# Even-layer MoBA heads: softmax weights normalised before their transposes, and the attention output produced directly in transposed layout

A Trainium2 kernel in raw Bass, reviewed for correctness before it was run.

## The reference

~~~python
import math
import jax
import jax.numpy as jnp
from jax import lax
import numpy as np
D_MODEL = 2048
BATCH = 1
SEQ = 256
DEPTH = 2
ROPE_THETA = 10000.0
RMS_EPS = 1e-6
DIFF_SUBLN_EPS = 1e-5
A_HEAD_DIM = 128
A_HEADS = D_MODEL // 256
A_WIDTH = A_HEADS * A_HEAD_DIM
MOBA_BLOCK = 256
MOBA_TOPK = 3
MOBA_Q_CHUNK = 64
B_HEAD_DIM = 128
B_HEADS = D_MODEL // 512
B_WIDTH = 2 * B_HEADS * B_HEAD_DIM
DENSE_Q_BLOCK = 128
EVEN_IN = 3 * A_WIDTH + 3 * B_WIDTH
EVEN_OUT = A_WIDTH + B_WIDTH
C_HEAD_DIM = 64
C_Q_HEADS = D_MODEL // C_HEAD_DIM
C_KV_HEADS = C_Q_HEADS // 8
C_WINDOW = 128
C_Q_WIDTH = C_Q_HEADS * C_HEAD_DIM
C_KV_WIDTH = C_KV_HEADS * C_HEAD_DIM
ODD_IN = C_Q_WIDTH + 2 * C_KV_WIDTH
FFN_HIDDEN = -(-8 * D_MODEL // (3 * 256)) * 256
N_EVEN = (DEPTH + 1) // 2
N_ODD = DEPTH // 2
N_MOD = 6
kernel_name = "hybrid_moba_diff_swa_adaln_trunk"
def rms_norm(x, w=None, eps=RMS_EPS):
    xf = x.astype(jnp.float32)
    y = xf * lax.rsqrt(jnp.mean(xf * xf, axis=-1, keepdims=True) + eps)
    if w is not None:
        y = y * w.astype(jnp.float32)
    return y.astype(x.dtype)
def rope_tables(seq, dim):
    pos = jnp.arange(seq, dtype=jnp.float32)
    inv_freq = ROPE_THETA ** (-jnp.arange(0, dim, 2, dtype=jnp.float32) / dim)
    ang = pos[:, None] * inv_freq[None, :]
    return jnp.cos(ang), jnp.sin(ang)
def apply_rope(x, cos, sin):
    xf = x.astype(jnp.float32)
    half = xf.shape[-1] // 2
    x1, x2 = xf[..., :half], xf[..., half:]
    out = jnp.concatenate([x1 * cos - x2 * sin, x2 * cos + x1 * sin], axis=-1)
    return out.astype(x.dtype)
def split_heads(t, n_heads, head_dim):
    bsz, seq, _ = t.shape
    return t.reshape(bsz, seq, n_heads, head_dim).transpose(0, 2, 1, 3)
def merge_heads(t):
    bsz, nh, seq, dh = t.shape
    return t.transpose(0, 2, 1, 3).reshape(bsz, seq, nh * dh)
def lambda_init_fn(layer):
    return 0.8 - 0.6 * math.exp(-0.3 * layer)
def moba_attention(q, k, v):
    bsz, nh, seq, dh = q.shape
    nb = -(-seq // MOBA_BLOCK)
    padded = nb * MOBA_BLOCK
    if padded != seq:
        pad = ((0, 0), (0, 0), (0, padded - seq), (0, 0))
        q, k, v = jnp.pad(q, pad), jnp.pad(k, pad), jnp.pad(v, pad)
    topk = min(MOBA_TOPK, nb)
    n_chunks = padded // MOBA_Q_CHUNK
    scale = dh ** -0.5
    kb = k.reshape(bsz, nh, nb, MOBA_BLOCK, dh)
    vb = v.reshape(bsz, nh, nb, MOBA_BLOCK, dh)
    k_mean = jnp.mean(kb.astype(jnp.float32), axis=3)
    q_chunks = jnp.moveaxis(q.reshape(bsz, nh, n_chunks, MOBA_Q_CHUNK, dh), 2, 0)
    b_idx = jnp.arange(bsz)[:, None, None, None]
    h_idx = jnp.arange(nh)[None, :, None, None]
    blk_ids = jnp.arange(nb)
    q_offs = jnp.arange(MOBA_Q_CHUNK)
    k_offs = jnp.arange(MOBA_BLOCK)
    def one_chunk(args):
        qi, ci = args
        q_pos = ci * MOBA_Q_CHUNK + q_offs
        own = (ci * MOBA_Q_CHUNK) // MOBA_BLOCK
        gate = jnp.einsum('bhqd,bhnd->bhqn', qi.astype(jnp.float32), k_mean)
        gate = jnp.where(blk_ids < own, gate, -jnp.inf)
        _, sel = lax.top_k(gate, topk)
        sel_valid = sel < own
        k_sel = kb[b_idx, h_idx, sel]
        v_sel = vb[b_idx, h_idx, sel]
        s_sel = jnp.einsum('bhqd,bhqjkd->bhqjk', qi, k_sel).astype(jnp.float32) * scale
        s_sel = jnp.where(sel_valid[..., None], s_sel, -jnp.inf)
        k_own = lax.dynamic_index_in_dim(kb, own, axis=2, keepdims=False)
        v_own = lax.dynamic_index_in_dim(vb, own, axis=2, keepdims=False)
        s_own = jnp.einsum('bhqd,bhkd->bhqk', qi, k_own).astype(jnp.float32) * scale
        k_pos = own * MOBA_BLOCK + k_offs
        s_own = jnp.where(k_pos[None, :] <= q_pos[:, None], s_own, -jnp.inf)
        logits = jnp.concatenate(
            [s_sel.reshape(bsz, nh, MOBA_Q_CHUNK, topk * MOBA_BLOCK), s_own], axis=-1)
        p = jax.nn.softmax(logits, axis=-1).astype(v.dtype)
        p_sel = p[..., :topk * MOBA_BLOCK].reshape(bsz, nh, MOBA_Q_CHUNK, topk, MOBA_BLOCK)
        p_own = p[..., topk * MOBA_BLOCK:]
        return (jnp.einsum('bhqjk,bhqjkd->bhqd', p_sel, v_sel)
                + jnp.einsum('bhqk,bhkd->bhqd', p_own, v_own))
    out = lax.map(one_chunk, (q_chunks, jnp.arange(n_chunks)))
    out = jnp.moveaxis(out, 0, 2).reshape(bsz, nh, padded, dh)
    return out[:, :, :seq]
def diff_attention(q, k, v, lam):
    bsz, n2, seq, dh = q.shape
    nh = n2 // 2
    n_blocks = seq // DENSE_Q_BLOCK
    scale = dh ** -0.5
    k_pos = jnp.arange(seq)
    q_offs = jnp.arange(DENSE_Q_BLOCK)
    q_blocks = jnp.moveaxis(q.reshape(bsz, n2, n_blocks, DENSE_Q_BLOCK, dh), 2, 0)
    def one_block(args):
        qi, bi = args
        q_pos = bi * DENSE_Q_BLOCK + q_offs
        s = jnp.einsum('bhqd,bhkd->bhqk', qi, k).astype(jnp.float32) * scale
        s = jnp.where(k_pos[None, :] <= q_pos[:, None], s, -jnp.inf)
        p = jax.nn.softmax(s, axis=-1).reshape(bsz, nh, 2, DENSE_Q_BLOCK, seq)
        w = (p[:, :, 0] - lam * p[:, :, 1]).astype(v.dtype)
        return jnp.einsum('bhqk,bhkd->bhqd', w, v)
    out = lax.map(one_block, (q_blocks, jnp.arange(n_blocks)))
    return jnp.moveaxis(out, 0, 2).reshape(bsz, nh, seq, v.shape[-1])
def sliding_window_sink_attention(q, k, v, sinks):
    bsz, n_q, seq, dh = q.shape
    n_kv = k.shape[1]
    grp = n_q // n_kv
    n_blocks = seq // C_WINDOW
    scale = dh ** -0.5
    pad = ((0, 0), (0, 0), (C_WINDOW, 0), (0, 0))
    kp, vp = jnp.pad(k, pad), jnp.pad(v, pad)
    q_blocks = jnp.moveaxis(q.reshape(bsz, n_kv, grp, n_blocks, C_WINDOW, dh), 3, 0)
    sink_logits = sinks.astype(jnp.float32).reshape(1, n_kv, grp, 1, 1)
    q_offs = jnp.arange(C_WINDOW)
    k_offs = jnp.arange(2 * C_WINDOW)
    def one_block(args):
        qi, bi = args
        kw = lax.dynamic_slice_in_dim(kp, bi * C_WINDOW, 2 * C_WINDOW, axis=2)
        vw = lax.dynamic_slice_in_dim(vp, bi * C_WINDOW, 2 * C_WINDOW, axis=2)
        q_pos = bi * C_WINDOW + q_offs
        k_pos = (bi - 1) * C_WINDOW + k_offs
        rel = q_pos[:, None] - k_pos[None, :]
        mask = (rel >= 0) & (rel < C_WINDOW) & (k_pos[None, :] >= 0)
        s = jnp.einsum('bkgqd,bksd->bkgqs', qi, kw).astype(jnp.float32) * scale
        s = jnp.where(mask, s, -jnp.inf)
        sink = jnp.broadcast_to(sink_logits, s.shape[:-1] + (1,))
        p = jax.nn.softmax(jnp.concatenate([s, sink], axis=-1), axis=-1)[..., :-1]
        return jnp.einsum('bkgqs,bksd->bkgqd', p.astype(v.dtype), vw)
    out = lax.map(one_block, (q_blocks, jnp.arange(n_blocks)))
    return jnp.moveaxis(out, 0, 3).reshape(bsz, n_q, seq, dh)
def even_mixer(h, w_in, w_out, lam_vecs, subln_w, lambda_init, cos_r, sin_r):
    proj = h @ w_in
    splits = [A_WIDTH, 2 * A_WIDTH, 3 * A_WIDTH,
              3 * A_WIDTH + B_WIDTH, 3 * A_WIDTH + 2 * B_WIDTH]
    aq, ak, av, bq, bk, bv = jnp.split(proj, splits, axis=-1)
    aq = apply_rope(split_heads(aq, A_HEADS, A_HEAD_DIM), cos_r, sin_r)
    ak = apply_rope(split_heads(ak, A_HEADS, A_HEAD_DIM), cos_r, sin_r)
    av = split_heads(av, A_HEADS, A_HEAD_DIM)
    ya = moba_attention(aq, ak, av)
    bq = apply_rope(split_heads(bq, 2 * B_HEADS, B_HEAD_DIM), cos_r, sin_r)
    bk = apply_rope(split_heads(bk, 2 * B_HEADS, B_HEAD_DIM), cos_r, sin_r)
    bv = split_heads(bv, B_HEADS, 2 * B_HEAD_DIM)
    lv = lam_vecs.astype(jnp.float32)
    lam = (jnp.exp(jnp.sum(lv[0] * lv[1])) - jnp.exp(jnp.sum(lv[2] * lv[3]))
           + lambda_init)
    yb = diff_attention(bq, bk, bv, lam)
    yb = rms_norm(yb, subln_w, DIFF_SUBLN_EPS) * (1.0 - lambda_init)
    y = jnp.concatenate([merge_heads(ya), merge_heads(yb)], axis=-1)
    return y @ w_out
def odd_mixer(h, w_in, b_in, w_out, b_out, sinks, cos_r, sin_r):
    proj = h @ w_in + b_in
    q, k, v = jnp.split(proj, [C_Q_WIDTH, C_Q_WIDTH + C_KV_WIDTH], axis=-1)
    q = apply_rope(split_heads(q, C_Q_HEADS, C_HEAD_DIM), cos_r, sin_r)
    k = apply_rope(split_heads(k, C_KV_HEADS, C_HEAD_DIM), cos_r, sin_r)
    v = split_heads(v, C_KV_HEADS, C_HEAD_DIM)
    y = sliding_window_sink_attention(q, k, v, sinks)
    return merge_heads(y) @ w_out + b_out
def swiglu(h, w_in, w_out):
    gate, up = jnp.split(h @ w_in, 2, axis=-1)
    return (jax.nn.silu(gate) * up) @ w_out
def setup_inputs(seed: int = 0) -> dict:
    key = jax.random.key(seed)
    ks = jax.random.split(key, 17)
    def nrm(k, shape, s):
        return jax.random.normal(k, shape, jnp.float32) * s
    return {
        "x": nrm(ks[0], (BATCH, SEQ, D_MODEL), 1.0),
        "c": nrm(ks[1], (BATCH, D_MODEL), 1.0),
        "ada_w": nrm(ks[2], (DEPTH, D_MODEL, N_MOD * D_MODEL), 0.5 * D_MODEL ** -0.5),
        "ada_b": nrm(ks[3], (DEPTH, N_MOD * D_MODEL), 0.02),
        "ab_w_in": nrm(ks[4], (N_EVEN, D_MODEL, EVEN_IN), D_MODEL ** -0.5),
        "ab_w_out": nrm(ks[5], (N_EVEN, EVEN_OUT, D_MODEL), EVEN_OUT ** -0.5),
        "diff_lambda": nrm(ks[6], (N_EVEN, 4, B_HEAD_DIM), 0.1),
        "diff_subln": 1.0 + nrm(ks[7], (N_EVEN, 2 * B_HEAD_DIM), 0.02),
        "swa_w_in": nrm(ks[8], (N_ODD, D_MODEL, ODD_IN), D_MODEL ** -0.5),
        "swa_b_in": nrm(ks[9], (N_ODD, ODD_IN), 0.02),
        "swa_w_out": nrm(ks[10], (N_ODD, C_Q_WIDTH, D_MODEL), C_Q_WIDTH ** -0.5),
        "swa_b_out": nrm(ks[11], (N_ODD, D_MODEL), 0.02),
        "swa_sinks": nrm(ks[12], (N_ODD, C_Q_HEADS), 0.5),
        "ffn_w_in": nrm(ks[13], (DEPTH, D_MODEL, 2 * FFN_HIDDEN), D_MODEL ** -0.5),
        "ffn_w_out": nrm(ks[14], (DEPTH, FFN_HIDDEN, D_MODEL), FFN_HIDDEN ** -0.5),
        "final_norm": 1.0 + nrm(ks[15], (D_MODEL,), 0.02),
    }
def reference(x, c, ada_w, ada_b, ab_w_in, ab_w_out, diff_lambda, diff_subln,
              swa_w_in, swa_b_in, swa_w_out, swa_b_out, swa_sinks,
              ffn_w_in, ffn_w_out, final_norm):
    seq = x.shape[1]
    cos_ab, sin_ab = rope_tables(seq, A_HEAD_DIM)
    cos_c, sin_c = rope_tables(seq, C_HEAD_DIM)
    cond = jax.nn.silu(c.astype(jnp.float32)).astype(x.dtype)
    for layer in range(DEPTH):
        mod = cond @ ada_w[layer] + ada_b[layer]
        sh1, sc1, g1, sh2, sc2, g2 = jnp.split(mod[:, None, :], N_MOD, axis=-1)
        h = rms_norm(x) * (1.0 + sc1) + sh1
        i = layer // 2
        if layer % 2 == 0:
            y = even_mixer(h, ab_w_in[i], ab_w_out[i], diff_lambda[i], diff_subln[i],
                           lambda_init_fn(layer), cos_ab, sin_ab)
        else:
            y = odd_mixer(h, swa_w_in[i], swa_b_in[i], swa_w_out[i], swa_b_out[i],
                          swa_sinks[i], cos_c, sin_c)
        x = x + g1 * y
        h = rms_norm(x) * (1.0 + sc2) + sh2
        x = x + g2 * swiglu(h, ffn_w_in[layer], ffn_w_out[layer])
    return rms_norm(x, final_norm)
_drawn_inputs = setup_inputs
def setup_inputs(seed=0):
    import zlib
    import numpy as np
    out = dict(_drawn_inputs(seed))
    spreads = {}
    factors = {'diff_subln': 8.0,
     'swa_b_in': 8.0,
     'swa_b_out': 8.0,
     'swa_sinks': 8.0,
     'final_norm': 2.741}
    for name, (base, spread) in spreads.items():
        noise = np.random.default_rng([zlib.crc32(name.encode()), seed]).standard_normal(out[name].shape)
        drawn = base * np.exp(spread * noise) if base else spread * noise
        out[name] = jnp.asarray(drawn.astype(out[name].dtype))
    for name, factor in factors.items():
        out[name] = (out[name] * factor).astype(out[name].dtype)
    return out
~~~

## The kernel before

This version passed the check below.

Parts that the change does not touch are left out, as marked.

~~~python
from contextlib import ExitStack
import numpy as np
import concourse.bass as bass
from concourse import mybir
ALU = mybir.AluOpType
ACT = mybir.ActivationFunctionType
F32 = mybir.dt.float32
F32R = mybir.dt.float32r
BF16 = mybir.dt.bfloat16
AX_X = mybir.AxisListType.X
ds = bass.ds
P = 128
D = 2048
SEQ = 256
TT = SEQ // P
NT = 512
KT = D // P
NB = D // NT
HID = 5632
HB = 256
ADA_COLS = 6 * D
RAW = 4
PAIRS = 4
ADA_RAW = 2
START_TILES = 32
START_SLOTS = 4
SPLITS = (16, 16, 12)
LAMBDA_INIT = 0.2
RMS_EPS = 1e-6
SUBLN_EPS = 1e-5
MASKED = -1e30
LO_CREDIT = 2 * RAW
USED_CREDIT = PAIRS
ADA_CREDIT = START_SLOTS
EVAC_CREDIT = 2
HT_CREDIT = 2
class Phase:
    def __init__(self, prev, n, blocks, pairs, ada, src=None, src0=0, evacs=None, lag=0, tiles_at=None):
        self.n, self.blocks, self.pairs, self.ada, self.lag, self.tiles_at = n, blocks, pairs, ada, lag, tiles_at
        self.evacs = blocks if evacs is None else evacs
# ... lines 41 to 75 left out
    def ada_steps(self, p):
        n = 2 * self.ada
        if self.tiles_at:
            return [a for a, at in enumerate(self.tiles_at) if at == p]
        if p < self.lag:
            return range(0)
        p, of = p - self.lag, 2 * self.quads - self.lag
        return range(n * p // of, n * (p + 1) // of)
SH1, SC1, G1, SH2, SC2, G2 = ((v, v + 6) for v in range(6))
MODS_AT = {1: 10, 2: 12, 3: 13}
GATES_AT = (9, 11, 12, 14)
AB_PE = {0: "scores", 4: "pT01", 6: "pT23", 8: "out", 11: "yT"}
AB_ACT = {4: "exps", 8: "copy0", 10: "copy2", 12: "norm", 15: "hi"}
AB_DVE = {4: "tops", 5: "recip", 8: "copy1", 10: "copy3", 12: "y", 15: "lo"}
TAIL_PE = {0: "scores", 4: "pT01", 6: "out", 9: "yT"}
TAIL_ACT = {4: "exps", 8: "copy0", 10: "norm", 13: "hi"}
TAIL_DVE = {3: "tops", 8: "copy1", 13: "lo"}
C_PE = {0: "scores", 3: "pT01", 4: "pT23", 6: "out"}
C_ACT = {4: "exps", 7: "copy0", 8: "copy2"}
C_TOPS, C_RECIP, C_HALVES = 4, 5, 9
C_BEHIND = (1, 3)
C_ROPED = (1, 3, 5)
C_UNITS = 8
AB_LATER = (0, 5, 1, 0)
AB_Q_AT = (2, 17, 13, 12)
AB_K_AT = (4, 22, 20, 20)
AB0_SLOT = (1, 2, 0)
C_LAST = 8 * 5 + 12
AB_OUT_ORDER = [(b, p) for b in range(2) for p in range(6)] + [(b, p) for b in range(2) for p in (6, 7)] + \
               [(b, p) for b in range(2, 4) for p in range(8)]
AB_OUT_TILES = (1, 4, 7, 9, 11, 12, 14, 15, 18, 20, 22, 24, 26, 28)
C_OUT_ORDER = [(b, p) for b in range(4) for p in range(4)] + [(b, p) for b in range(4) for p in range(4, 8)]
FIRST_TILES = ((5, 6, 8, 10, 13, 15), (5, 7, 11, 15))
FIRST_ISSUES = {1: 0, 2: 1, 4: 2, 5: 3, 6: 4, 7: 5}
AB_OUT_DONE = [AB_OUT_ORDER.index((b, 7)) + 1 for b in range(4)]
AHEAD = PAIRS
XT_ORDER = ((0, 0), (0, 2), (0, 3), (0, 1), (1, 0), (1, 1), (1, 2), (1, 3))
def c_base(w):
    return 8 * (w // 2) + 12 + 4 * (w % 2)
def heads_before(u, kind):
    return {"A": 4 * u, "B": 2 * u + 4, "C": 4 * u - 4}[kind]
def kernel_program(nc, T):
# ... lines 118 to 121 left out
    START = phase(1, 0, 0, START_TILES // 2)
# ... lines 123 to 125 left out
    UNIT = [(AB0, 0), (AB1, 0), (AB23, 0), (AB23, 1)]
    AB_OUT = phase(1, 4, 8, 7, src="ab_out", tiles_at=AB_OUT_TILES)
    FFN = []
    C_KV = C_Q = C_OUT = None
    for layer in range(2):
# ... lines 131 to 139 left out
        if layer == 0:
            C_KV = phase(1, 1, 8, 0, src="swa_in")
            C_Q = phase(4, 1, 8, 0, src="swa_in", src0=4)
            C_OUT = phase(1, 4, 8, 0, src="swa_out", evacs=8)
    assert chain[-1].ada0 == 96
    with ExitStack() as ctx:
        def sb(name, shape, dt=F32):
            return ctx.enter_context(nc.sbuf_tensor(name, shape, dt))
        def sem(name):
            return ctx.enter_context(nc.semaphore(name))
# ... lines 150 to 184 left out
        ps = ctx.enter_context(nc.psum_tensor("ps", [P, 8 * 512], F32))
# ... lines 186 to 265 left out
        hTl_done = sem("hT_lo_done")
        roped = sem("roped")
        qT_done = sem("qT_done")
        qT_copied = sem("qT_copied")
        kT_done = sem("kT_done")
        kT_copied = sem("kT_copied")
        scores_done = sem("scores_done")
        top_done = sem("top_done")
        probs_done = sem("probs_done")
        scaled_act = sem("c_probs_scaled_act")
        scaled_dve = sem("c_probs_scaled_dve")
        rden_done = sem("c_rden_done")
        w_done = sem("w_done")
        pT_done = sem("pT_done")
        pT_act = sem("pT_copied_act")
        pT_dve = sem("pT_copied_dve")
        o_done = sem("o_done")
        sub_sq = sem("subln_square_done")
        sub_ms = sem("subln_mean_done")
        sub_root = sem("subln_root_done")
        y_done = sem("y_done")
        yT_done = sem("yT_done")
        yTh_done = sem("yT_hi_done")
        yTl_done = sem("yT_lo_done")
        out_dve = sem("out_half_scaled_dve")
        out_act = sem("out_half_scaled_act")
        out_landed = sem("out_landed")
        CONSTS = 6
# ... lines 294 to 347 left out
        def _(pool):
# ... lines 349 to 359 left out
            pool.dma_start(rope_ab[:, :, :, :], T["rope_ab"]).then_inc(s_const, 16)
            pool.dma_start(subln[:, :], T["subln"].partition_broadcast(P)).then_inc(s_const, 16)
            pool.dma_start(sinks[:, :], T["sinks"].partition_broadcast(P)).then_inc(s_const, 16)
            pool.dma_start(rope_c[:, :, :, :], T["rope_c"]).then_inc(s_const, 16)
# ... lines 364 to 376 left out
        def _(act):
            def hi(ph, i, p):
# ... lines 379 to 382 left out
                nc.scalar.activation(w_hi[:, p % PAIRS, :, :], raw[:, t % RAW, 2 * (p % 2):2 * (p % 2) + 2, :],
                                     ACT.Copy).then_inc(hi_ready, 1)
            def square_tile(j, t):
                return nc.scalar.activation(squared[:, t, ds(j * NT, NT)], x[:, t, ds(j * NT, NT)], ACT.Square,
# ... lines 387 to 391 left out
            def final_half(t):
                act.wait_ge(inverse_final, t + 1)
                nc.scalar.activation(xn[:, t, 0:D // 2], xg[:, t, 0:D // 2], ACT.Copy,
                                     scale=rstd[:, t:t + 1]).then_inc(out_act, 1)
            def norm(n, ready, nxt=None):
                act.wait_ge(x_half, n)
                square_tile(NB - 1, 0).then_inc(ssq_half[0], 1)
                act.wait_ge(ms_half[0], n)
                nc.scalar.activation(rstd[:, 2:3], ssq[:, 2:3], ACT.Sqrt).then_inc(root_half[0], 1)
                if n == 4:
                    final_half(0)
# ... lines 403 to 407 left out
                act.wait_ge(ms_half[1], n)
                nc.scalar.activation(rstd[:, 3:4], ssq[:, 3:4], ACT.Sqrt).then_inc(root_half[1], 1)
                if n == 4:
                    final_half(1)
            def normalise_last(n):
                act.wait_ge(rstd_last, n)
                for c in range(2, 4):
                    nc.scalar.activation(xn[:, 1, c * NT:(c + 1) * NT], x[:, 1, c * NT:(c + 1) * NT], ACT.Copy,
                                         scale=rstd[:, 1:2]).then_inc(xn_act, 1)
            def norm_out(n, nxt):
                shift, scale = mod[:, n // 2, 3 * (n % 2), :], mod[:, n // 2, 3 * (n % 2) + 1, :]
# ... lines 419 to 426 left out
                def halve(b, banks):
# ... lines 428 to 431 left out
                    nc.scalar.activation(xT_hi[:, 2 * b:2 * (b + banks), :],
                                         bank(b, banks).rearrange("p (k s) -> p k s", s=SEQ), ACT.Copy).then_inc(xh_done, 1)
                normalise_last(n)
                act.wait_ge(mods_ready, MODS_AT[n])
# ... lines 436 to 446 left out
            def gate_row(n):
                act.wait_ge(gate_spread, n + 1)
                nc.scalar.activation(gate[:, D // 2:D], bank(6, 2), ACT.Copy).then_inc(gate_copied_act, 1)
            def copy_qT(u):
                act.wait_ge(qT_done, u + 1)
                nc.scalar.activation(qT, bank(4, 2).rearrange("p (h s) -> p h s", h=4), ACT.Copy).then_inc(qT_copied, 1)
            def copy_kT(u):
                act.wait_ge(kT_done, u + 1)
                nc.scalar.activation(kT, bank(6, 2).rearrange("p (h s) -> p h s", h=4), ACT.Copy).then_inc(kT_copied, 1)
            def copy_v(u):
                act.wait_ge(pair_used, UNIT[u][0].used(UNIT[u][1], 2) if u else USED_CREDIT + AB0.pair(0, 22))
                nc.scalar.activation(v_ab, bank(2 * (u % 2) if u else 2, 2).rearrange("p (t n) -> p t n", t=TT),
                                     ACT.Copy).then_inc(v_copied, 1)
            def exps(u, scale, pr, c=False):
                act.wait_ge(top_done, u + 1)
                if c:
                    nc.scalar.activation(sinke[:, :, :], sinkd[:, :, :], ACT.Exp)
                for t in range(TT):
                    for h in range(4):
                        at0 = (6 + h // 2) * 512 + 128 * (h % 2) if c else 6 * 512 + 128 * h
                        src = ps[:, 4 * 512 + 256 * h:4 * 512 + 256 * h + 256] if t else ps[:, at0:at0 + 128]
                        last = nc.scalar.activation(pr[:, h, 128 * t:128 + 256 * t], src, ACT.Exp,
                                                    bias=negtop[:, t, h:h + 1], scale=scale,
                                                    accum_out=den[:, t, h:h + 1])
                last.then_inc(probs_done, 1)
            def copy_pT(dst, done, b=7):
                act.wait_ge(pT_done, done)
                nc.scalar.activation(dst, bank(b)[:, 0:384], ACT.Copy).then_inc(pT_act, 1)
            def sub_norm(u):
                act.wait_ge(o_done, u + 1)
                act.wait_ge(y_done, u)
                for t in range(TT):
                    for h in range(2):
                        last = nc.scalar.activation(y[:, t, 256 * h:256 * h + 256],
                                                    ps[:, (4 + t) * 512 + 256 * h:(4 + t) * 512 + 256 * h + 256],
                                                    ACT.Square, accum_out=ssq[:, 4 + 2 * t + h:5 + 2 * t + h])
                last.then_inc(sub_sq, 1)
                act.wait_ge(sub_ms, u - 1)
                nc.scalar.activation(rstd[:, 4:8], ssq[:, 4:8], ACT.Sqrt).then_inc(sub_root, 1)
            def y_hi(u, at, n, b):
                act.wait_ge(yT_done, u + 1)
                nc.scalar.activation(hT_hi[:, ds(at, n), :], ps[:, b * 512:b * 512 + n * SEQ].rearrange("p (k s) -> p k s", k=n),
                                     ACT.Copy).then_inc(yTh_done, 1)
            act.wait_ge(s_c, 16)
            nc.scalar.activation(c_cols[:, :], c_cols[:, :], ACT.Silu).then_inc(s_silu_c, 1)
            act.wait_ge(cond_spread, 1)
            nc.scalar.activation(cond[:, 0:D // 2], bank(0, 2), ACT.Copy).then_inc(cond_half, 1)
            for t in range(TT):
                act.wait_ge(x_landed[t], 16)
# ... lines 496 to 498 left out
            act.wait_ge(ms_done, 1)
            nc.scalar.activation(rstd[:, 2:4], ssq[:, 2:4], ACT.Sqrt).then_inc(root_done, 1)
            act.wait_ge(rstd_done, 1)
            def normalise(c):
# ... lines 503 to 507 left out
            for j in range(8):
# ... lines 509 to 519 left out
                nc.scalar.activation(xT_hi[:, 2 * j:2 * j + 2, :], bank(6 + j % 2).rearrange("p (k s) -> p k s", k=2),
                                     ACT.Copy).then_inc(x0h_done, 1)
                if j == 0:
                    normalise(1)
                for n in range(3 * j + (j == 7), 3 * j + 3):
                    hi(AB0, 0, n)
                if j == 0:
                    normalise(2)
                    normalise(3)
            hi(AB1, 0, 0)
            copy_v(0)
            def ab_stage(stage, u, kind):
                if stage == "exps":
                    exps(u, 128 ** -0.5, probs)
                if stage == "copy0":
                    copy_pT(probs[:, 0, :], heads_before(u, kind) + 1)
                if stage == "copy2" and kind == "A":
                    copy_pT(probs[:, 2, :], heads_before(u, kind) + 3)
                if stage == "norm" and kind == "B":
                    sub_norm(u)
                if stage == "hi":
                    y_hi(u, 4 * u, 4, 6)
            def ab(i, prev):
                for n in range(24):
                    if i > 1 or n:
                        hi(*UNIT[i], n)
                    ab_stage(AB_ACT.get(n - AB_LATER[i]), i - 1, prev)
                    if i == 1 and n == 1:
                        act.wait_ge(s_setup, 1)
                        nc.scalar.activation(lam[:, 2:4], lam[:, 0:2], ACT.Exp).then_inc(lam_exp, 1)
                    if n == 2 and i > 1:
                        copy_kT(i - 1)
                        copy_v(i - 1)
# ... lines 553 to 578 left out
            def ffn(layer):
# ... lines 580 to 587 left out
                def hidden_hi(h0, j, b):
                    act.wait_ge(hidT_done, HT_CREDIT + h0 + j + 1)
                    nc.scalar.activation(hT_hi[:, ds(2 * j, 2), :], bank(4 + b).rearrange("p (k s) -> p k s", k=2),
                                         ACT.Copy).then_inc(hTh_done, 1)
                for s, (fin, fout) in enumerate(FFN[layer]):
                    def body(i, first=False):
# ... lines 594 to 626 left out
            def c_early(g):
                for w in range(C_UNITS):
                    if g == c_base(w) + C_HALVES:
                        act.wait_ge(yT_done, 4 + w + 1)
                        nc.scalar.activation(hT_hi[:, 2 * w:2 * w + 2, :], yT_c, ACT.Copy).then_inc(yTh_done, 1)
                    if g == c_base(w) + C_RECIP:
                        pr = probs_c[w % 2]
# ... lines 634 to 639 left out
            def c_stages(g):
# ... lines 641 to 649 left out
                if g == 11:
                    act.wait_ge(kT_done, 5)
                    nc.scalar.activation(kT_c, bank(4, 2).rearrange("p (g s) -> p g s", g=4), ACT.Copy).then_inc(kT_copied, 1)
                for c in range(4):
                    for half, at in ((0, 6), (1, 10)):
                        if g == 8 * (c + 1) + at:
                            act.wait_ge(qT_done, 5 + 2 * c + half)
                            nc.scalar.activation(qT[:, 2 * half:2 * half + 2, :],
                                                 bank(2).rearrange("p (h s) -> p h s", h=2), ACT.Copy).then_inc(qT_copied, 1)
            for c in range(4):
                for p in range(8):
# ... lines 661 to 677 left out
        def _(dve):
# ... lines 679 to 697 left out
            def with_bias(layer, vec, n):
                dve.drain()
                tt(mod[:, layer, vec:vec + n, :], mod[:, layer, vec:vec + n, :], ada_bias[:, layer, vec:vec + n, :],
                   ALU.add).then_inc(mods_ready, 1)
            def gate_row(n):
                dve.wait_ge(gate_spread, n + 1)
# ... lines 704 to 724 left out
            def normalise(t, c):
                nc.vector.tensor_scalar(xn[:, t, c * NT:(c + 1) * NT], x[:, t, c * NT:(c + 1) * NT],
                                        rstd[:, t:t + 1], None, ALU.mult).then_inc(xn_dve[t], 1)
            def last_update(n, t, used):
                j = slice((NB - 1) * NT, NB * NT)
# ... lines 730 to 734 left out
                dve.drain()
                tt(x[:, t, j], x[:, t, j], upd[:, t, :], ALU.add).then_inc((x_half, evacuated)[t], 1)
            def norm(n, used, nxt):
                last_update(n, 0, used)
                mean_square(n, 0)
# ... lines 740 to 752 left out
            def final_norm(used):
                j = slice((NB - 1) * NT, NB * NT)
                for t in range(TT):
# ... lines 756 to 760 left out
                    nc.vector.tensor_scalar(xn[:, t, D // 2:D], xg[:, t, D // 2:D], rstd[:, t:t + 1], None,
                                            ALU.mult).then_inc(out_dve, 1)
            def norm_out(n, nxt):
                shift, scale = mod[:, n // 2, 3 * (n % 2), :], mod[:, n // 2, 3 * (n % 2) + 1, :]
# ... lines 765 to 798 left out
            def ab_rope(i, b):
# ... lines 800 to 809 left out
                nc.vector.engine_nop().then_inc(roped, 1)
            def tops(u, scale, c_at=None):
                dve.wait_ge(scores_done, u + 1)
                if c_at is None:
# ... lines 814 to 820 left out
                if c_at is None:
                    nc.vector.tensor_scalar(negtop[:, :, :], top[:, :, :], -scale, None, ALU.mult).then_inc(top_done, 1)
                    return
                sink = sinks[:, ds(c_at, 4)].unsqueeze(1).broadcast_to([P, TT, 4])
                stt(out=top[:, :, :], in0=top[:, :, :], scalar=scale, in1=sink, op0=ALU.mult, op1=ALU.max)
                dve.drain()
                tt(sinkd[:, :, :], sink, top[:, :, :], ALU.subtract)
                nc.vector.tensor_scalar(negtop[:, :, :], top[:, :, :], -1.0, None, ALU.mult).then_inc(top_done, 1)
            def recip(u):
                dve.wait_ge(probs_done, u + 1)
                nc.vector.reciprocal(rden[:, 0, :, :], den[:, :, :])
                dve.drain()
            def c_residue(w):
                dve.wait_ge(yTh_done, 4 + w + 1)
                tt(hT_lo[:, 2 * w:2 * w + 2, :], yT_c, hT_hi[:, 2 * w:2 * w + 2, :].bitcast(F32),
                   ALU.subtract).then_inc(yTl_done, 1)
            def c_early(g):
                for w in range(C_UNITS):
# ... lines 839 to 843 left out
                    if g == c_base(w) + C_RECIP:
                        dve.wait_ge(probs_done, 4 + w + 1)
                        tt(den[:, :, :], den[:, :, :], sinke[:, :, :], ALU.add)
                        dve.drain()
                        nc.vector.reciprocal(rden[:, 0, :, :], den[:, :, :]).then_inc(rden_done, 1)
                        dve.drain()
                        heads = probs_c[w % 2].rearrange("p (e i) n -> p e i n", e=2)
# ... lines 851 to 875 left out
                        w = probs[:, 2 * h, 128 * t:128 + 256 * t]
                        nc.vector.tensor_scalar(w, w, rden[:, 0, t, 2 * h:2 * h + 1], None, ALU.mult)
                dve.drain()
                for h in range(2):
                    for t in range(TT):
                        w = probs[:, 2 * h, 128 * t:128 + 256 * t]
                        last = stt(out=w, in0=probs[:, 2 * h + 1, 128 * t:128 + 256 * t],
                                   scalar=rden[:, 0, t, 2 * h + 1:2 * h + 2], in1=w, op0=ALU.mult, op1=ALU.add)
                last.then_inc(w_done, 1)
            def copy_pT(dst, done, b):
                dve.wait_ge(pT_done, done)
                nc.vector.tensor_copy(dst, bank(b)[:, 0:384]).then_inc(pT_dve, 1)
            def y_out(u, kind):
                dve.wait_ge(o_done, u + 1)
                if kind == "B":
                    dve.wait_ge(sub_sq, u - 1)
                    nc.vector.tensor_scalar(ssq[:, 4:8], ssq[:, 4:8], 1.0 / 256, SUBLN_EPS, ALU.mult, ALU.add).then_inc(sub_ms, 1)
                    dve.wait_ge(sub_root, u - 1)
                    nc.vector.reciprocal(rstd[:, 4:8], rstd[:, 4:8])
                    dve.drain()
                    nc.vector.tensor_scalar(rstd[:, 4:8], rstd[:, 4:8], 1.0 - LAMBDA_INIT, None, ALU.mult)
                    dve.drain()
                    for t in range(TT):
                        for h in range(2):
                            last = stt(out=y[:, t, 256 * h:256 * h + 256],
                                       in0=ps[:, (4 + t) * 512 + 256 * h:(4 + t) * 512 + 256 * h + 256],
                                       scalar=rstd[:, 4 + 2 * t + h:5 + 2 * t + h], in1=subln[:, :],
                                       op0=ALU.mult, op1=ALU.mult)
                else:
                    for t in range(TT):
                        last = tt(y[:, t, :].rearrange("p (h d) -> p h d", h=4),
                                  bank(4 + t).rearrange("p (h d) -> p h d", h=4),
                                  rden[:, 0, t, :].unsqueeze(2).broadcast_to([P, 4, 128]), ALU.mult)
                last.then_inc(y_done, 1)
            def y_lo(u, at, n, b):
                dve.wait_ge(yTh_done, u + 1)
                tt(hT_lo[:, ds(at, n), :], ps[:, b * 512:b * 512 + n * SEQ].rearrange("p (k s) -> p k s", k=n),
                   hT_hi[:, ds(at, n), :].bitcast(F32), ALU.subtract).then_inc(yTl_done, 1)
            def scale_bias():
                dve.wait_ge(s_bias, 16)
                for layer in range(2):
                    scales = ada_bias[:, layer, 1:5:3, :]
                    nc.vector.tensor_scalar(scales, scales, 1.0, None, ALU.add)
            def setup():
                dve.wait_ge(s_const, 16 * CONSTS)
# ... lines 921 to 926 left out
                dve.drain()
                nc.vector.tensor_reduce(lam[:, 0:2], prod, AX_X, ALU.add).then_inc(s_setup, 1)
            dve.wait_ge(cond_spread, 1)
            nc.vector.tensor_copy(cond[:, D // 2:D], bank(2, 2))
# ... lines 931 to 936 left out
            for j in range(8):
# ... lines 938 to 952 left out
                pair_mods = mod[:, 0, 0:2, 2 * j:2 * j + 2]
                tt(pair_mods, pair_mods, ada_bias[:, 0, 0:2, 2 * j:2 * j + 2], ALU.add).then_inc(mods_ready, 1)
            lo(AB0, 0, 21)
            residue(7)
            lo(AB0, 0, 22)
            lo(AB0, 0, 23)
            setup()
            def ab_stage(stage, u, kind):
                B = kind == "B"
                if stage == "tops":
                    tops(u, 128 ** -0.5)
                if stage == "recip" and not B:
                    recip(u)
                if stage == "copy1":
                    copy_pT(probs[:, 2 if B else 1, :], heads_before(u, kind) + 2, 6)
                if stage == "copy3" and not B:
                    copy_pT(probs[:, 3, :], heads_before(u, kind) + 4, 6)
                if stage == "y" and not B:
                    y_out(u, kind)
                if stage == "lo":
                    y_lo(u, 4 * u, 4, 6)
            def ab(i, prev):
                for n in range(24):
                    lo(*UNIT[i], n)
                    if i == 1 and n in (1, 3):
                        ab_rope(0, n // 2)
                    ab_stage(AB_DVE.get(n - AB_LATER[i]), i - 1, prev)
                    if i == 1 and n == 3:
                        dve.wait_ge(lam_exp, 1)
                        tt(lam[:, 0:1], lam[:, 3:4], lam[:, 2:3], ALU.subtract)
                        dve.drain()
                        nc.vector.tensor_scalar(lam[:, 0:1], lam[:, 0:1], -LAMBDA_INIT, None, ALU.add)
                    if i == 3 and n == 4:
                        with_bias(0, 2, 1)
                    if n == 11:
                        ab_rope(i, 0)
                    if n == 19:
                        ab_rope(i, 1)
                    if prev == "A":
                        ada_behind(*UNIT[i], n)
                        continue
                    if n == 4:
                        ada_behind(*UNIT[i], 5)
                        combine(i - 1)
                    if n == 12:
                        y_out(i - 1, prev)
                    if n not in (5, 11):
                        ada_behind(*UNIT[i], n)
                    if n == 12:
                        ada_behind(*UNIT[i], 11)
            def update(j, b, used, gates=0):
                if j == 2:
                    dve.wait_ge(gate_copied_act, gates)
                dve.wait_ge(pair_used, used)
                src = bank(2 * b, 2).rearrange("p (t n) -> p t n", t=TT)
                tt(upd, src, gate[:, ds(j * NT, NT)].unsqueeze(1).broadcast_to([P, TT, NT]), ALU.mult)
                dve.drain()
                xs = x[:, :, ds(j * NT, NT)]
                tt(xs, xs, upd, ALU.add).then_inc(evacuated, 1)
            ab(1, "A")
            ab(2, "A")
            ab(3, "B")
            for n in range(32):
                lo(AB_OUT, 0, n)
                ab_stage(TAIL_DVE.get(n), 3, "B")
                if n == 4:
                    ada_behind(AB_OUT, 0, 4)
                    combine(3)
                if n == 10:
                    y_out(3, "B")
                if n == 16:
                    gate_row(0)
                if n in (17, 19, 27):
                    j = (17, 19, 27).index(n)
                    dve.drain()
                    update(j, j % 2, USED_CREDIT + AB_OUT.pair(0, AB_OUT_DONE[j]), 1)
                if n != 4:
                    ada_behind(AB_OUT, 0, n)
            def to_norm(n, nxt, used, mods):
                with_bias(*mods)
                norm(n, used, nxt)
                norm_out(n, nxt)
            def ffn(layer):
                h0 = 22 * layer
                def gated(ph, h0, j, b):
                    dve.wait_ge(silu_done, h0 + j + 1)
                    dve.wait_ge(hidT_done, h0 + j + 1)
                    tt(hid[:, b, :, :], bank(2 * b, 2).rearrange("p (t n) -> p t n", t=TT)[:, :, HB:2 * HB],
                       silu[:, b, :, :], ALU.mult).then_inc(evacuated, 1)
                def hidden_lo(h0, j, b):
                    dve.wait_ge(hTh_done, h0 + j + 1)
# ... lines 1044 to 1096 left out
            def biased(ph, i, c):
                dve.wait_ge(pair_used, ph.used(i, 0))
                dve.wait_ge(bias_landed, 16 * (c + 1))
                tt(q_c, bank(2 if c == 1 else 0, 2).rearrange("p (t n) -> p t n", t=TT),
                   bias_c.unsqueeze(1).broadcast_to([P, TT, NT]), ALU.add).then_inc(evacuated, 1)
                dve.drain()
            def first_half(b):
# ... lines 1104 to 1106 left out
                tt(half_c[b], bank(0, 2).rearrange("p (t n) -> p t n", t=TT),
                   bias_o.unsqueeze(1).broadcast_to([P, TT, NT]), ALU.add).then_inc(evacuated, 1)
            def c_keys():
                for t in range(TT):
# ... lines 1111 to 1137 left out
            def both_halves(b):
# ... lines 1139 to 1145 left out
                xs = x[:, :, ds(b * NT, NT)]
                tt(xs, xs, h, ALU.add).then_inc(evacuated, 1)
            def into_x(b):
                dve.wait_ge(gate_copied_act, 3)
# ... lines 1150 to 1171 left out
        def _(pe):
            mm = nc.tensor.matmul
            def tr(out, in_):
                return nc.tensor.transpose(out, in_, ident[:, :])
            def pair(ph, i, b, p, slot, hi, lo, q=None, ps0=0, ps1=None):
                q = b * ph.pairs + p if q is None else q
                ps1 = ph.pairs if ps1 is None else ps1
# ... lines 1179 to 1283 left out
            def c_outputs(pr, v):
                for i in range(2):
                    for e in range(2):
                        mm(yT_c[64 * e:64 * e + 64, i, :], v(0), pr[:, 2 * e + i, 0:SEQ], start=True, stop=False)
                    for e in range(2):
                        last = mm(yT_c[64 * e:64 * e + 64, i, P:SEQ], v(1), pr[:, 2 * e + i, SEQ:3 * P], start=False, stop=True)
                last.then_inc(yT_done, 1)
            def p_transposes(src, b):
                for k in range(3):
                    last = tr(bank(b)[:, k * P:(k + 1) * P], src[:, k * P:(k + 1) * P])
                last.then_inc(pT_done, 1)
            def outputs(pTs, v, o0, o1):
                for h, pT in enumerate(pTs):
                    mm(o0(h), pT[:, 0:P], v(h, 0), start=True, stop=True)
                for h, pT in enumerate(pTs):
                    mm(o1(h), pT[:, P:2 * P], v(h, 0), start=True, stop=False)
                    last = mm(o1(h), pT[:, 2 * P:3 * P], v(h, 1), start=False, stop=True)
                last.then_inc(o_done, 1)
            def y_transposes(u, src, n, b):
                pe.wait_ge(y_done, u + 1)
                for k in range(n):
                    for t in range(TT):
                        last = tr(ps[:, b * 512 + k * SEQ + t * P:b * 512 + k * SEQ + (t + 1) * P],
                                  src[:, t, k * P:(k + 1) * P])
                last.then_inc(yT_done, 1)
            pe.wait_ge(s_ident, 16)
            pe.wait_ge(s_silu_c, 1)
            for c in range(KT):
                last = tr(ps[:, c * P:(c + 1) * P], c_cols[:, c:c + 1].broadcast_to([P, P]))
            last.then_inc(cond_spread, 1)
            first_blocks(0)
            first_blocks(1)
# ... lines 1316 to 1321 left out
            def ab_stage(stage, u, kind):
                B = kind == "B"
                if stage == "scores":
                    if u == 0:
                        pe.wait_ge(s_setup, 1)
                    pe.wait_ge(qT_copied, u + 1)
                    pe.wait_ge(kT_copied, u + 1)
                    scores(lambda h: qT[:, h, :], lambda h: kT[:, h, :])
                if stage == "pT01":
                    if B:
                        pe.wait_ge(w_done, u - 1)
                    else:
                        pe.wait_ge(probs_done, u + 1)
                    p_transposes(probs[:, 0, :], 7)
                    p_transposes(probs[:, 2 if B else 1, :], 6)
                if stage == "pT23" and not B:
                    pe.wait_ge(pT_act, 2 * u + 1)
                    p_transposes(probs[:, 2, :], 7)
                    pe.wait_ge(pT_dve, 2 * u + 1)
                    p_transposes(probs[:, 3, :], 6)
                if stage == "out":
                    done = u + 3 if B else 2 * u + 2
                    pe.wait_ge(pT_act, done)
                    pe.wait_ge(pT_dve, done)
                    pe.wait_ge(v_copied, u + 1)
                    d = 256 if B else 128
                    outputs([probs[:, h, :] for h in range(0, 4, 2 if B else 1)],
                            lambda h, t: v_ab[:, t, d * h:d * h + d],
                            lambda h: bank(4)[:, d * h:d * h + d], lambda h: bank(5)[:, d * h:d * h + d])
                if stage == "yT":
                    y_transposes(u, y, 4, 6)
            def ab(i, prev):
                for b in range(3):
                    if b == (i > 1):
                        pe.wait_ge(v_copied, i)
                    else:
                        pe.wait_ge(evacuated, EVAC_CREDIT + (2 * i + 1 if b == 2 else 2 * i))
                    for p in range(8):
                        n = 8 * b + p
                        pair(*UNIT[i], b, p, (i + b) % 2, xT_hi, xT_lo)
                        ab_stage(AB_PE.get(n - AB_LATER[i]), i - 1, prev)
                        if i == 1 and n == AB_Q_AT[0]:
                            q_transposes(0)
                        if i == 1 and n == AB_K_AT[0]:
                            k_transposes(0)
                        if n == AB_Q_AT[i]:
                            q_transposes(i)
                        if n == AB_K_AT[i]:
                            pe.wait_ge(yTl_done, i)
                            k_transposes(i)
            ab(1, "A")
            ab(2, "A")
            ab(3, "B")
            for n, (b, p) in enumerate(AB_OUT_ORDER[:28]):
                if p == 0 and b == 1:
                    pe.wait_ge(v_copied, 4)
                elif p == 0:
                    pe.wait_ge(evacuated, AB_OUT.block(0, b) + 1)
                if n == 12:
                    pe.wait_ge(yTl_done, 4)
                pair(AB_OUT, 0, b, p, b % 2, hT_hi, hT_lo, q=n)
                ab_stage(TAIL_PE.get(n), 3, "B")
# ... lines 1384 to 1389 left out
            norm_blocks(1, AB_OUT)
            def blocks(ph, hi, lo, slot=0, x_at=None, before=None, behind=None, tiles=False):
                def body(i, first=False):
                    for b in range(ph.blocks):
# ... lines 1394 to 1448 left out
            def c_transposes(w, last_two):
# ... lines 1450 to 1455 left out
                pe.wait_ge(scaled_dve, w + 1)
                pe.wait_ge(yTl_done, u)
                p_transposes(pr[:, 1, :], 3)
                pe.wait_ge(qT_copied, 4 + min(w + 2, C_UNITS))
# ... lines 1460 to 1467 left out
            def c_stages(g):
                for w in range(C_UNITS):
                    u, c, half, stage = 4 + w, w // 2, w % 2, C_PE.get(g - c_base(w))
                    pr = probs_c[half]
                    if stage == "scores":
                        pe.wait_ge(qT_copied, 5 + w)
                        pe.wait_ge(kT_copied, 5)
                        if w:
                            pe.wait_ge(probs_done, u)
                            pe.wait_ge(pT_act, 2 * u - 3)
                            pe.wait_ge(pT_dve, 2 * u - 3)
# ... lines 1479 to 1506 left out
            for n, (b, p) in enumerate(C_OUT_ORDER[:28]):
# ... lines 1508 to 1514 left out
                if b == 0:
                    pe.wait_ge(yTl_done, 5 + p)
                pair(C_OUT, 0, b, p, b % 2 if late else 0, hT_hi, hT_lo, q=n, ps0=4 * late, ps1=4 + 4 * late)
                c_stages(g)
# ... lines 1519 to 1577 left out
def kernel(**inputs):
# ... lines 1579 to 1582 left out
    T = {k: nc.dram_tensor(f"in_{k}", v.shape, F32, kind="ExternalInput").ap() for k, v in arrays.items()}
    T["out"] = nc.dram_tensor("out", (SEQ, D), F32, kind="ExternalOutput").ap()
# ... lines 1585 to 1590 left out
~~~

## The change

For the two units of MoBA ("A") heads, the change scales the probabilities by the reciprocal denominator on ScalarE before they are transposed. The output matmuls can then use V as the stationary operand and leave the output already transposed in PSUM banks 4 and 5. This removes the VectorE scaling pass, the `y` buffer and eight TensorE transposes per A unit, and the hi/lo split reads banks 4 and 5 directly. Differential ("B") units keep the old route, with `o_done` and `y_done` renumbered to count only those units.

~~~diff
--- before.py
+++ after.py
@@ -84,10 +84,10 @@
 SH1, SC1, G1, SH2, SC2, G2 = ((v, v + 6) for v in range(6))
 MODS_AT = {1: 10, 2: 12, 3: 13}
 GATES_AT = (9, 11, 12, 14)
 AB_PE = {0: "scores", 4: "pT01", 6: "pT23", 8: "out", 11: "yT"}
-AB_ACT = {4: "exps", 8: "copy0", 10: "copy2", 12: "norm", 15: "hi"}
-AB_DVE = {4: "tops", 5: "recip", 8: "copy1", 10: "copy3", 12: "y", 15: "lo"}
+AB_ACT = {4: "exps", 5: "scale", 8: "copy0", 10: "copy2", 12: "norm", 13: "hiA", 15: "hi"}
+AB_DVE = {4: "tops", 5: "recip", 8: "copy1", 10: "copy3", 13: "loA", 15: "lo"}
 TAIL_PE = {0: "scores", 4: "pT01", 6: "out", 9: "yT"}
 TAIL_ACT = {4: "exps", 8: "copy0", 10: "norm", 13: "hi"}
 TAIL_DVE = {3: "tops", 8: "copy1", 13: "lo"}
 C_PE = {0: "scores", 3: "pT01", 4: "pT23", 6: "out"}
@@ -274,8 +274,10 @@
         probs_done = sem("probs_done")
         scaled_act = sem("c_probs_scaled_act")
         scaled_dve = sem("c_probs_scaled_dve")
         rden_done = sem("c_rden_done")
+        ab_rden = sem("ab_rden_done")
+        ab_scaled = sem("ab_probs_scaled")
         w_done = sem("w_done")
         pT_done = sem("pT_done")
         pT_act = sem("pT_copied_act")
         pT_dve = sem("pT_copied_dve")
@@ -468,14 +470,23 @@
                         last = nc.scalar.activation(pr[:, h, 128 * t:128 + 256 * t], src, ACT.Exp,
                                                     bias=negtop[:, t, h:h + 1], scale=scale,
                                                     accum_out=den[:, t, h:h + 1])
                 last.then_inc(probs_done, 1)
+            def scale_probs(u):
+                act.wait_ge(ab_rden, u + 1)
+                for h in range(4):
+                    for t in range(TT):
+                        part = probs[:, h, 128 * t:128 + 256 * t]
+                        last = nc.scalar.activation(part, part, ACT.Copy, scale=rden[:, 0, t, h:h + 1])
+                    if h % 2:
+                        last.then_inc(ab_scaled, 1)
             def copy_pT(dst, done, b=7):
                 act.wait_ge(pT_done, done)
                 nc.scalar.activation(dst, bank(b)[:, 0:384], ACT.Copy).then_inc(pT_act, 1)
             def sub_norm(u):
-                act.wait_ge(o_done, u + 1)
-                act.wait_ge(y_done, u)
+                act.wait_ge(o_done, u - 1)
+                if u > 2:
+                    act.wait_ge(y_done, u - 2)
                 for t in range(TT):
                     for h in range(2):
                         last = nc.scalar.activation(y[:, t, 256 * h:256 * h + 256],
                                                     ps[:, (4 + t) * 512 + 256 * h:(4 + t) * 512 + 256 * h + 256],
@@ -534,11 +545,15 @@
                 if stage == "copy0":
                     copy_pT(probs[:, 0, :], heads_before(u, kind) + 1)
                 if stage == "copy2" and kind == "A":
                     copy_pT(probs[:, 2, :], heads_before(u, kind) + 3)
+                if stage == "scale" and kind == "A":
+                    scale_probs(u)
                 if stage == "norm" and kind == "B":
                     sub_norm(u)
-                if stage == "hi":
+                if stage == "hiA" and kind == "A":
+                    y_hi(u, 4 * u, 4, 4)
+                if stage == "hi" and kind == "B":
                     y_hi(u, 4 * u, 4, 6)
             def ab(i, prev):
                 for n in range(24):
                     if i > 1 or n:
@@ -884,29 +899,23 @@
                 last.then_inc(w_done, 1)
             def copy_pT(dst, done, b):
                 dve.wait_ge(pT_done, done)
                 nc.vector.tensor_copy(dst, bank(b)[:, 0:384]).then_inc(pT_dve, 1)
-            def y_out(u, kind):
-                dve.wait_ge(o_done, u + 1)
-                if kind == "B":
-                    dve.wait_ge(sub_sq, u - 1)
-                    nc.vector.tensor_scalar(ssq[:, 4:8], ssq[:, 4:8], 1.0 / 256, SUBLN_EPS, ALU.mult, ALU.add).then_inc(sub_ms, 1)
-                    dve.wait_ge(sub_root, u - 1)
-                    nc.vector.reciprocal(rstd[:, 4:8], rstd[:, 4:8])
-                    dve.drain()
-                    nc.vector.tensor_scalar(rstd[:, 4:8], rstd[:, 4:8], 1.0 - LAMBDA_INIT, None, ALU.mult)
-                    dve.drain()
-                    for t in range(TT):
-                        for h in range(2):
-                            last = stt(out=y[:, t, 256 * h:256 * h + 256],
-                                       in0=ps[:, (4 + t) * 512 + 256 * h:(4 + t) * 512 + 256 * h + 256],
-                                       scalar=rstd[:, 4 + 2 * t + h:5 + 2 * t + h], in1=subln[:, :],
-                                       op0=ALU.mult, op1=ALU.mult)
-                else:
-                    for t in range(TT):
-                        last = tt(y[:, t, :].rearrange("p (h d) -> p h d", h=4),
-                                  bank(4 + t).rearrange("p (h d) -> p h d", h=4),
-                                  rden[:, 0, t, :].unsqueeze(2).broadcast_to([P, 4, 128]), ALU.mult)
+            def y_out(u):
+                dve.wait_ge(o_done, u - 1)
+                dve.wait_ge(sub_sq, u - 1)
+                nc.vector.tensor_scalar(ssq[:, 4:8], ssq[:, 4:8], 1.0 / 256, SUBLN_EPS, ALU.mult, ALU.add).then_inc(sub_ms, 1)
+                dve.wait_ge(sub_root, u - 1)
+                nc.vector.reciprocal(rstd[:, 4:8], rstd[:, 4:8])
+                dve.drain()
+                nc.vector.tensor_scalar(rstd[:, 4:8], rstd[:, 4:8], 1.0 - LAMBDA_INIT, None, ALU.mult)
+                dve.drain()
+                for t in range(TT):
+                    for h in range(2):
+                        last = stt(out=y[:, t, 256 * h:256 * h + 256],
+                                   in0=ps[:, (4 + t) * 512 + 256 * h:(4 + t) * 512 + 256 * h + 256],
+                                   scalar=rstd[:, 4 + 2 * t + h:5 + 2 * t + h], in1=subln[:, :],
+                                   op0=ALU.mult, op1=ALU.mult)
                 last.then_inc(y_done, 1)
             def y_lo(u, at, n, b):
                 dve.wait_ge(yTh_done, u + 1)
                 tt(hT_lo[:, ds(at, n), :], ps[:, b * 512:b * 512 + n * SEQ].rearrange("p (k s) -> p k s", k=n),
@@ -961,16 +970,17 @@
                 B = kind == "B"
                 if stage == "tops":
                     tops(u, 128 ** -0.5)
                 if stage == "recip" and not B:
-                    recip(u)
+                    dve.wait_ge(probs_done, u + 1)
+                    nc.vector.reciprocal(rden[:, 0, :, :], den[:, :, :]).then_inc(ab_rden, 1)
                 if stage == "copy1":
                     copy_pT(probs[:, 2 if B else 1, :], heads_before(u, kind) + 2, 6)
                 if stage == "copy3" and not B:
                     copy_pT(probs[:, 3, :], heads_before(u, kind) + 4, 6)
-                if stage == "y" and not B:
-                    y_out(u, kind)
-                if stage == "lo":
+                if stage == "loA" and not B:
+                    y_lo(u, 4 * u, 4, 4)
+                if stage == "lo" and B:
                     y_lo(u, 4 * u, 4, 6)
             def ab(i, prev):
                 for n in range(24):
                     lo(*UNIT[i], n)
@@ -994,9 +1004,9 @@
                     if n == 4:
                         ada_behind(*UNIT[i], 5)
                         combine(i - 1)
                     if n == 12:
-                        y_out(i - 1, prev)
+                        y_out(i - 1)
                     if n not in (5, 11):
                         ada_behind(*UNIT[i], n)
                     if n == 12:
                         ada_behind(*UNIT[i], 11)
@@ -1018,9 +1028,9 @@
                 if n == 4:
                     ada_behind(AB_OUT, 0, 4)
                     combine(3)
                 if n == 10:
-                    y_out(3, "B")
+                    y_out(3)
                 if n == 16:
                     gate_row(0)
                 if n in (17, 19, 27):
                     j = (17, 19, 27).index(n)
@@ -1298,10 +1308,16 @@
                 for h, pT in enumerate(pTs):
                     mm(o1(h), pT[:, P:2 * P], v(h, 0), start=True, stop=False)
                     last = mm(o1(h), pT[:, 2 * P:3 * P], v(h, 1), start=False, stop=True)
                 last.then_inc(o_done, 1)
+            def outputs_T(u):
+                for h in range(4):
+                    yT = ps[:, 4 * 512 + h * SEQ:4 * 512 + (h + 1) * SEQ]
+                    mm(yT, v_ab[:, 0, h * P:(h + 1) * P], probs[:, h, 0:SEQ], start=True, stop=False)
+                    last = mm(yT[:, P:SEQ], v_ab[:, 1, h * P:(h + 1) * P], probs[:, h, SEQ:3 * P], start=False, stop=True)
+                last.then_inc(yT_done, 1)
             def y_transposes(u, src, n, b):
-                pe.wait_ge(y_done, u + 1)
+                pe.wait_ge(y_done, u - 1)
                 for k in range(n):
                     for t in range(TT):
                         last = tr(ps[:, b * 512 + k * SEQ + t * P:b * 512 + k * SEQ + (t + 1) * P],
                                   src[:, t, k * P:(k + 1) * P])
@@ -1330,12 +1346,13 @@
                 if stage == "pT01":
                     if B:
                         pe.wait_ge(w_done, u - 1)
                     else:
-                        pe.wait_ge(probs_done, u + 1)
+                        pe.wait_ge(ab_scaled, 2 * u + 1)
                     p_transposes(probs[:, 0, :], 7)
                     p_transposes(probs[:, 2 if B else 1, :], 6)
                 if stage == "pT23" and not B:
+                    pe.wait_ge(ab_scaled, 2 * u + 2)
                     pe.wait_ge(pT_act, 2 * u + 1)
                     p_transposes(probs[:, 2, :], 7)
                     pe.wait_ge(pT_dve, 2 * u + 1)
                     p_transposes(probs[:, 3, :], 6)
@@ -1343,13 +1360,14 @@
                     done = u + 3 if B else 2 * u + 2
                     pe.wait_ge(pT_act, done)
                     pe.wait_ge(pT_dve, done)
                     pe.wait_ge(v_copied, u + 1)
-                    d = 256 if B else 128
-                    outputs([probs[:, h, :] for h in range(0, 4, 2 if B else 1)],
-                            lambda h, t: v_ab[:, t, d * h:d * h + d],
-                            lambda h: bank(4)[:, d * h:d * h + d], lambda h: bank(5)[:, d * h:d * h + d])
-                if stage == "yT":
+                    if B:
+                        outputs([probs[:, h, :] for h in (0, 2)], lambda h, t: v_ab[:, t, 256 * h:256 * h + 256],
+                                lambda h: bank(4)[:, 256 * h:256 * h + 256], lambda h: bank(5)[:, 256 * h:256 * h + 256])
+                    else:
+                        outputs_T(u)
+                if stage == "yT" and B:
                     y_transposes(u, y, 4, 6)
             def ab(i, prev):
                 for b in range(3):
                     if b == (i > 1):
@@ -1364,8 +1382,10 @@
                             q_transposes(0)
                         if i == 1 and n == AB_K_AT[0]:
                             k_transposes(0)
                         if n == AB_Q_AT[i]:
+                            if prev == "A":
+                                pe.wait_ge(yTl_done, i)
                             q_transposes(i)
                         if n == AB_K_AT[i]:
                             pe.wait_ge(yTl_done, i)
                             k_transposes(i)
~~~

## The check

The check is the build for the chip, then a run in the instruction-level simulator with its race detector on. The run must end, and the outputs must be finite and agree with the reference within bounds. The ways it can end:

A. it passes
B. a data race: two accesses to the same memory (SBUF, PSUM or DRAM) that nothing orders, a PSUM bank conflict among them
C. a semaphore race: a wait that different increments can meet, or an increment or clear that is not ordered with a wait and can change what the wait sees
D. deadlock or hang: instructions wait on each other for ever, whether the build finds the cycle, the simulator stops, or the run times out
E. NaN or inf turns up in an output or on the way
F. wrong values: finite, but they differ from the reference by more than the check allows
G. a read of memory that was never written or still holds another tile's data, or an access out of bounds
H. the build refuses the kernel: no space, an operand or instruction that the hardware rules do not allow, or a check of the builder such as low-precision accumulation
I. the chip stops the program with an error

## The review, before the run

**Layout and numerics.** After the transposes, `probs[:, h, 0:256]` holds keys 0–127 against all 256 queries, and `[256:384]` holds keys 128–255 against queries 128–255. `outputs_T` computes `v0.T @ probs[:, h, 0:SEQ]`, then adds `v1.T @ probs[:, h, SEQ:3 * P]` on `yT[:, P:SEQ]`. That is the causal product as [d, s]. Head h sits at column `4 * 512 + h * SEQ`, which is the k-th chunk that `y_hi(u, 4 * u, 4, 4)` reads. All 1024 columns are written. Scaling each row before the product is equivalent; any extra rounding is like that of `combine`, which also rewrites `probs` in place.

**PSUM accumulation.** Two heads share a bank. The Trainium skill's PSUM page says a first matmul clears the written-bits of the whole bank. Head h's pair is finished before head h+1's `start=True`, so nothing is lost. The partial `stop=True` has a precedent in `c_outputs`.

**`rden` and `probs`.**
- DVE waits `probs_done >= u+1` and increments `ab_rden` on the reciprocal. ACT waits `ab_rden >= u+1`, so exps, reciprocal and scale are ordered, and the dropped `drain` has no DVE reader left behind it.
- `rden` is next rewritten behind `probs_done` of the next unit, which ACT raises after `scale_probs`.
- `ab_scaled` rises after h=1 and h=3: 1, 2 for u=0 and 3, 4 for u=1. PE waits `2*u+1` and `2*u+2`, which match.
- The transposed copies overwrite `probs` only behind `pT_done`, which follows those PE waits.
- The next `exps` waits `top_done`, which needs later scores on PE, after `outputs_T` has read `probs`.

**Banks 4 and 5.**
- Scores for t=1 were there. `out` waits `pT_act >= 2*u+2`, and those ACT copies come after `exps`, so the scores have been read.
- `y_lo` waits `yTh_done`, so ACT and DVE do not read the banks together.
- `q_transposes(i)` reuses the banks, and the added `pe.wait_ge(yTl_done, i)` covers both readers.
- Banks 6 and 7 are free before `k_transposes`, because `out` waited on all four copies.

**Counts.**
- `o_done` and `y_done` now reach 1 and 2 for u=2 and u=3. `sub_norm`, `y_out` and `y_transposes` use `u - 1`, and the reuse wait is `u - 2` for u=3 only.
- Reuse of `y` at u=3 is ordered, because `o_done >= 2` follows `y_transposes(2)` on PE.
- `yT_done`, `yTh_done` and `yTl_done` still rise once per unit to 4, so the C waits of `4 + w + 1` hold. `pT_*` counts are unchanged.
- `v_ab` is overwritten by `copy_v` behind `pair_used` of the next unit's last block, which is after `outputs_T`.

**Deadlock.**
- i=1 has offset 5: PE scores at 5, pT01 at 9, out at 13, Q at 17. ACT has exps at 9, scale at 10, hiA at 18. DVE has recip at 10, loA at 18.
- i=2 has offset 1: PE out at 9, Q at 13; hiA and loA at 14.
- PE therefore waits for work one step ahead on ACT and DVE. With four pair slots, `hi`/`lo` of step 18 needs only pair 14, so they can get there.
- `hi(n)` is issued before the scale wait of the same n, so DVE's `lo(n)` is not blocked.
- `ab_rope(i, 0)` at n=11 needs only block 0 of the unit.

**Least trusted place.** ACT's `copy_qT(i)` call is not in the shown text. If it stood before hiA (n=18 for i=1, n=14 for i=2), ACT would wait for a transpose that waits for `yTl_done`, in a cycle. The visible pattern puts ACT copies four steps after their PE producer: pT01 at 4 with copy0 at 8, scores at 0 with exps at 4, K at 22 with `copy_kT` at 2 of the next unit. `AHEAD = PAIRS` agrees. That gives 21 and 17, both after hiA. A hidden wait on the old `y_done` or `o_done` values would also hang, but nothing shown suggests one.

**Build.** APs, dtypes and the scale pointer `rden[:, 0, t, h:h+1]` have precedents. Both matmul operands were already matmul operands, with roles swapped. Two more semaphores are unlikely to matter.

A 0.86, B 0.03, C 0.01, D 0.05, E 0.01, F 0.02, G 0.01, H 0.01, I 0.00

Forecast: A

## The result

The version passed the check. It also gave the right result on a Trainium2 chip.

## Which parts matter

Each of these was run through the same check:

- the change without its part at lines 472 to 540 (from `def copy_pT(dst, done, b=7):`) of the kernel before: deadlocked ("DeadlockException: Deadlock detected! / simulate(): machine quiescent with 53 timeline(s) still parked — deadlock: /   core 0 I-171: parked on SemWait { wait: SyncWait { sync_type: semaphore, id: 129, ant_name: Some("ada_tile_done"), wait_mode: sem_ge_imm, wait_value: Some(41), wait_reg: None }, receive_overhead_ns: 0 }")

## Why

The passing check, with its race detector on, and the correct chip run decide the case. The shown lines explain why the riskiest places among them hold.

**ScalarE and VectorE handshake.** `exps` raises `probs_done`. DVE waits for it, and the reciprocal itself carries `.then_inc(ab_rden, 1)`. ACT then passes `act.wait_ge(ab_rden, u + 1)` and scales in place. In the A units `rden` is now read by ACT behind that increment and no longer by a later DVE instruction, so the old `drain` can go.

The scale is applied while partitions are queries, so `rden[:, 0, t, h:h+1]` is a valid per-partition factor. After the transposes partitions are keys, and the same operand would scale the wrong axis (not run).

**Counts of `ab_scaled`.** ACT increments after h=1 and h=3, so the values are 1, 2 for u=0 and 3, 4 for u=1. PE waits `2 * u + 1` and `2 * u + 2`. The transposed copies overwrite `probs` only behind `pT_done`, which PE raises later.

**The run with a part left out.** Lines 472 to 540 hold `scale_probs`, the new `sub_norm` waits and ACT's new stage branches. Without them that run deadlocked.

In code order the waiter is PE's "pT01" stage, at n = 4 + 5 = 9 of `ab(1, "A")`. In the full version its holder is ACT's "scale" stage, at n = 5 + 5 = 10 of the same unit. With the part gone, ACT has no "scale" branch, so nothing increments `ab_scaled`, and PE's wait for 1 cannot be met.

The printed message names only a waiter on `ada_tile_done`, so this chain is read from the code. The same part also fixed `sub_norm`. Its old `act.wait_ge(o_done, u + 1)` asks for 3 at u=2, while only the two B units now raise `o_done`. That run stops at the first hole, in `ab(1, "A")`, before ACT reaches `sub_norm`, so it does not test the second.

**Banks 4 and 5.** `outputs_T` writes where the scores for t=1 lay. PE waits `pT_act` and `pT_dve` at `2 * u + 2` first, and those copies follow `exps`.

The finished output stays in these banks until `y_hi` and `y_lo` have read it, and `q_transposes(i)` writes them next. The added `pe.wait_ge(yTl_done, i)` orders this. Without it, PE at n=17 (i=1) or n=13 (i=2) could overwrite banks that ACT and DVE read at n=18 or n=14. The K-side wait, at n=22 or n=20, comes too late (not run).

That wait does not close a cycle over pair slots. At n=17 PE has already issued pair 17, and weights for step 18 reuse the slot of pair 14, so ACT and DVE can reach step 18.

**Accumulation.** Two heads share a bank. Each head's `start=True` and `start=False` matmuls are adjacent. Issuing all `start=True` matmuls first would clear the bits of the earlier head in each bank, and that head's second product would overwrite instead of add (not run).

**Renumbering.** `o_done` and `y_done` reach 1 and 2 at u=2 and u=3, matching `u - 1` in `sub_norm`, `y_out` and `y_transposes`. `yT_done`, `yTh_done` and `yTl_done` still rise once per unit to 4, so the later C waits stay right.

**Not settled.** No run removes the Q-side wait, the bank choice or the renumbering alone. The place of `copy_qT(i)` in ACT's stream is not in the printed text; only the pass shows that it closes no cycle.

## On a chip

A simulator pass would not by itself settle real engine timing, nor the accumulation bits, where the Trainium skill's PSUM page says a mistake gives wrong numbers with no error. This version also gave the right result on a Trainium2 chip, so neither spoiled that run. Nothing shown covers repeated runs or other timings.

## The review in hindsight

The forecast was right. The deciding steps were the numeric checks: `ab_scaled` as 1, 2 and 3, 4 against `2*u+1` and `2*u+2`, `o_done` and `y_done` renumbered by `u - 1`, and the new `yTl_done` wait matched with loA one step later at n=18 and n=14. The slot argument, "With four pair slots, `hi`/`lo` of step 18 needs only pair 14", is what closed the possible hang over pair slots.

One argument was weaker than stated. For the unseen `copy_qT(i)` call the review wrote "The visible pattern puts ACT copies four steps after their PE producer". That holds for K at 22 in unit 1, but K in unit 2 is at 20 while `copy_kT` is still at n=2 of the next unit, which is six steps. The guess that the Q copy falls after hiA was therefore an inference, rightly named as the least trusted place. The pass shows that no cycle arises, without showing the step.

## What to carry to other kernels

When a stage moves to another engine, check that the new increment, the new waits and the stage branch that issues it all arrive together: here the change without its ACT part deadlocked. When only some units keep raising a semaphore, recount every wait on it from the first unit that still does. When a result stays in PSUM for its readers, find the next writer of those banks and the wait that holds it back, then check that the readers can get there without that writer. The Trainium skill's PSUM page gives the reason to keep the accumulating matmuls of heads that share a bank and quadrant adjacent, head by head, when each head opens with its own `start=True`.
